# A change to a kernel

A Trainium2 kernel in raw Bass. Each change is traced through the code before it is run; then its result is given, and at the end why.

## The inputs

From the reference program:

~~~python
D_MODEL = 1024
BATCH = 1
SEQ = 256
DEPTH = 2
CHUNK = 64
Q_BLOCK = 128
HEAD_DIM = 64
N_HEADS_TOTAL = D_MODEL // HEAD_DIM
N_HEADS_B = N_HEADS_TOTAL // 4
N_HEADS_A = (N_HEADS_TOTAL - N_HEADS_B) // 2
N_HEADS_C = N_HEADS_TOTAL - N_HEADS_A - N_HEADS_B
DIFF_QK_DIM = HEAD_DIM // 2
DIFF_V_DIM = HEAD_DIM
WIDTH_A = N_HEADS_A * HEAD_DIM
WIDTH_B = N_HEADS_B * DIFF_V_DIM
WIDTH_C = N_HEADS_C * HEAD_DIM
B_QK_WIDTH = N_HEADS_B * 2 * DIFF_QK_DIM
D_MIX = WIDTH_A + WIDTH_B + WIDTH_C
IN_COLS = 3 * WIDTH_A + 2 * B_QK_WIDTH + WIDTH_B + 3 * WIDTH_C
LEFT_CHUNKS = 8
BAND = (LEFT_CHUNKS + 1) * CHUNK
REL_CLIP = 128
D_FF = 2816
NORM_EPS = 1e-6
NEG_INF = -1e30
FFN_RESIDUAL_WEIGHT = 0.5
MEM_LEN = 256
NSA_HEADS = 8
NSA_GROUPS = 2
NSA_HEAD_DIM = 64
CMP_BLOCK = 32
CMP_STRIDE = 16
CMP_HIDDEN = 4 * NSA_HEAD_DIM
SEL_BLOCK = 64
N_SEL = 16
WINDOW = 512
NSA_QBLOCK = 64
FORCE_SCORE = 1e4
GLA_HEADS = 4
GLA_HEAD_DK = 64
GLA_HEAD_DV = 128
GLA_RANK = 16
GLA_TAU = 16.0
def setup_inputs(seed=0):
    out = dict(first_inputs(seed))
    for name, value in second_inputs(seed + 1).items():
        if name != "x":
            out[name + "_2"] = value
    return out
def setup_inputs(seed=0):
    import zlib
    import numpy as np
    out = dict(_drawn_inputs(seed))
    spreads = {}
    factors = {'diff_lambda_q1': 3.687,
     'diff_lambda_k1': 8.0,
     'mem_2': 2.956,
     'ln_mix_2': 8.0,
     'b_merge_2': 8.0,
     'nsa_q_norm_2': 8.0,
     'nsa_k_norm_2': 8.0,
     'cmp_pe_2': 30.772,
     'gla_b_gate_2': 8.0,
     'gla_norm_2': 8.0,
     'mem_norm_2': 8.0,
     'mem_w_kv_2': 2.824,
     'mem_q_norm_2': 8.0,
     'mem_k_norm_2': 8.0,
     'ln_mlp_2': 5.934}
    for name, (base, spread) in spreads.items():
        noise = np.random.default_rng([zlib.crc32(name.encode()), seed]).standard_normal(out[name].shape)
        drawn = base * np.exp(spread * noise) if base else spread * noise
        out[name] = jnp.asarray(drawn.astype(out[name].dtype))
    for name, factor in factors.items():
        out[name] = (out[name] * factor).astype(out[name].dtype)
    return out
~~~

## The kernel

This version passes the check below. Parts that the changes do not touch are left out, as marked.

~~~python
import math
from collections import Counter
from contextlib import ExitStack
from dataclasses import dataclass
from typing import Any
import numpy as np
import concourse.bass as bass
from concourse import mybir
F32 = mybir.dt.float32
F32R = mybir.dt.float32r
BF16 = mybir.dt.bfloat16
I32 = mybir.dt.int32
# ... lines 13 to 16 left out
S = 256
MT = S // P
D = 1024
KD = D // P
L = 2
# ... lines 22 to 24 left out
PIECE = 1024
HEAD = P + 3 * L * KD
RING = 7
RING_HI = 5
FIRST_HALVES = 3
AHEAD = 4
D_FF = 2816
FFN_STRIPS = D_FF // 256
# ... lines 33 to 37 left out
FFN_PIECES = FFN_STRIPS * 6
PIECES1 = 2 * FFN_PIECES + COLS1 // 512 * 4 + KD
MLP_STRIPS = 4096 // 512
N_CMP = 15
PIECES2 = 2 * 4 + 13 * 4 + 12 + KD + MLP_STRIPS * 8
PIECES = L * (PIECES1 + PIECES2)
LEVELS = (128, 64, 32, 16, 8, 4, 2, 1)
SCORE, TURNED, OUT = (4, 5), 6, 7
# ... lines 46 to 48 left out
VALUE_COL = {"stick": [768, 896, 2048], "band": [2176, 2304, 2432]}
# ... lines 50 to 69 left out
def mix1_order():
# ... lines 71 to 74 left out
    for piece in pieces:
# ... lines 76 to 80 left out
        for step in MIX1_STEPS.get(piece, "").split():
            what, at = step.split(":")
            if what in ("take", "norm", "row"):
                order.append((what, int(at)))
            elif what == "qk":
                order.append((what, KINDS[at]))
            else:
                order.append((what, KINDS[at[0]], int(at[1])))
# ... lines 89 to 149 left out
class Memory:
# ... lines 151 to 154 left out
    lo: Any
    x: Any
    h_hi: Any
    h_lo: Any
# ... lines 159 to 176 left out
SEMAPHORES = (
    "hi", "lo", "half_hi", "half_lo", "used", "rows", "quarter",
# ... lines 179 to 199 left out
def memory(nc, T, stack):
    def sb(name, shape, dtype=F32):
        return stack.enter_context(nc.sbuf_tensor(name, list(shape), dtype))
    with nc.sbuf_tensor("raw", [P, RING, PIECE], F32) as raw:
        pass
    lo = sb("lo", [P, RING, PIECE], F32R)
    return Memory(
        nc=nc, T=T, raw=raw, lo=lo,
        h_hi=sb("h_hi", [P, KD, S], F32R),
        h_lo=sb("h_lo", [P, KD, S], F32R),
        hi=sb("hi", [P, RING_HI, PIECE], F32R),
# ... lines 211 to 224 left out
class Views:
    def __init__(self, M):
        big, special, extra, consts, small = M.big, M.special, M.extra, M.consts, M.small
        at = [0]
        def cell(n):
            at[0] += n
            assert at[0] <= 500, at
            return small[:, at[0] - n:at[0]]
        self.ident = consts[:, 0:P]
        self.pre1 = consts[:, P:HEAD].rearrange("p (l i k) -> p l i k", l=L, i=3)
# ... lines 235 to 259 left out
        self.pre2 = special[:, 5600:5648].rearrange("p (l i k) -> p l i k", l=L, i=3)
# ... lines 261 to 281 left out
        self.soft2 = [big[:, at:at + 1024].rearrange("p (b c) -> p b c", b=2) for at in (1024, 4096)]
# ... lines 283 to 309 left out
        self.w1 = [[a[:, at:at + 1024] for a, at in places] for places in (
# ... lines 311 to 317 left out
        self.decays = [big[:, at:at + 1024].rearrange("p (l t) -> p l t", l=4) for at in (4688, 5712)]
# ... lines 319 to 367 left out
def sp_program(M, V, sem, landed):
    sp, T = M.nc.sync, M.T
    n = Counter()
    def piece():
# ... lines 372 to 376 left out
        used = slice(0, 2 * half_width(c))
# ... lines 378 to 393 left out
        load(V.band, T["band"][layer])
        if layer == 0:
            load(V.mem_rows, T["mem"].rearrange("b (m p) d -> p (b m) d", p=P), "mem_rows")
    def second_mixer(layer):
        if layer == 0:
            sp.wait_ge(sem["xlo"], 8 * 3 * L)
            load(V.masks_flat, T["masks"], "masks")
        else:
            sp.wait_ge(sem["x"], 4 * (3 * L + 2 * layer - 1))
        for target, name in ((V.w2, "w2"), (V.w_gate, "w_gate"), (V.pe_rows, "pe"), (V.b_gate, "b_gate")):
            load(target, T[name][layer])
        load(V.gla_gain, T["gla_gain"][layer].rearrange("(p o) -> p o", o=1))
        load(V.mem_gain, T["mem_gain"][layer])
        for target, name in ((V.b_merge, "b_merge"), (V.gain12, "gain12")):
            load(target, T[name][layer].partition_broadcast(P))
        load(V.cmp_gain, T["cmp_gain"][layer].partition_broadcast(32))
        load(V.mem_turned, T["mem_turned"], "mem_in")
    def first_stage():
        n["piece"] += 1
        for i in range(2):
            sp.dma_start(V.first[i], T["first"][i]).then_inc(sem[f"first{i}"], 16)
        piece()
        sp.dma_start(V.x_turned, T["x_turned"]).then_inc(sem["x_turned"], 16)
        for _ in range(2):
            piece()
        for m in range(MT):
            if m:
                sp.wait_ge(sem["used"], 1)
                sp.wait_ge(sem["xlo"], 4)
            piece()
            sp.dma_start(M.x[:, m, :], T["x"].rearrange("b (m p) d -> p (b m) d", p=P)[:, m, :]).then_inc(
                sem[f"x_in{m}"], 16)
        load(M.consts[:, HEAD:], T["consts"][:, HEAD:], "const")
        load(V.pre2, T["pre2"].rearrange("l p i k -> p l i k"), "pre2")
        sp.wait_ge(sem["cells"], 1)
        for m in range(MT):
            load(V.pos_i[:, m:m + 1], T["positions"].rearrange("b (p o) -> p (b o)", o=1)[m * P:m * P + P, :], "rot")
        ends = T["positions"].rearrange("b (n t) -> (b n) t", t=16)
        for g in range(2):
            sp.dma_start(V.pos_i[16 * g:16 * g + 15, 2:3], ends[1:16, 15:16],
                         allow_slow_non_contiguous=True).then_inc(sem["rot"], 16)
        load(V.inv_freq, T["consts"][:, HEAD + 848:HEAD + 856], "rot")
    for layer in range(L):
        if layer == 0:
            first_stage()
        else:
            for _ in range(8):
                piece()
        first_mixer(layer)
        while n["piece"] < layer * PIECES1 + PIECES1 - FFN_PIECES + 8:
            piece()
        if layer == L - 1:
            second_mixer(0)
        while n["piece"] < (layer + 1) * PIECES1:
            piece()
    for layer in range(L):
        while n["piece"] < L * PIECES1 + layer * PIECES2 + 8:
            piece()
        for kv in range(2):
            if kv:
                sp.wait_ge(sem["z_nk"], layer + 1)
            for i, target in enumerate(V.w1[kv]):
                piece()
                sp.dma_start(target, T["w1"][layer, kv, i]).then_inc(sem[f"w1_{kv}"], 16)
        while n["piece"] < L * PIECES1 + (layer + 1) * PIECES2 - 8 * MLP_STRIPS + 8:
            piece()
        if layer + 1 < L:
            second_mixer(layer + 1)
        while n["piece"] < L * PIECES1 + (layer + 1) * PIECES2:
            piece()
def halves_before(s):
    gated = L * 2 * FFN_STRIPS
    return s if s < gated else gated + 2 * (s - gated)
def half_width(c):
    at = (c - L * PIECES1) % PIECES2 if c >= L * PIECES1 else 0
    z3 = 4 * STRIPS2.index("z3")
    return WIDTH_Z3 if z3 <= at < z3 + 4 else PIECE // 2
def in_mixer(c):
    block, at = divmod(c, PIECES1) if c < L * PIECES1 else divmod(c - L * PIECES1, PIECES2)
    if c < L * PIECES1:
# ... lines 474 to 483 stand in the diff
    pool = M.nc.gpsimd
    for c in range(FIRST_HALVES):
        for i in range(2):
            w = slice(512 * i, 512 * i + 512)
            raw = M.raw[:, c, w] if c else V.first_weights[i]
            pool.wait_ge(sem["hi" if i else "half_hi"], c + 1)
            pool.tensor_tensor(M.lo[:, c, w], raw, f32(M.hi[:, c, w]), ALU.subtract).then_inc(
                sem["lo"] if i else sem["half_lo"], 1)
    quarters = 0
    for c in range(FIRST_HALVES, PIECES):
        slot, slot_hi = c % RING, c % RING_HI
        pool.wait_ge(sem["hi"], c + 1)
        if by_halves(c):
            for i in range(2):
                w = slice(512 * i, 512 * i + 512)
                pool.tensor_tensor(M.lo[:, slot, w], M.raw[:, slot, w], f32(M.hi[:, slot_hi, w]),
                                   ALU.subtract).then_inc(sem["lo"] if i else sem["half_lo"], 1)
            continue
        parts = 4 if in_mixer(c) else 1
        if parts == 4:
            pool.wait_ge(sem["lo"], c)
        for i in range(parts):
            whole = 2 * half_width(c)
            w = slice(i * whole // parts, (i + 1) * whole // parts)
            t = pool.tensor_tensor(M.lo[:, slot, w], M.raw[:, slot, w], f32(M.hi[:, slot_hi, w]), ALU.subtract)
            if i == parts - 1:
                t.then_inc(sem["lo"], 1)
            elif c < L * PIECES1:
                t.then_inc(sem["quarter"], 1)
                quarters += 1
                pool.wait_ge(sem["quarter"], quarters)
def pe_program(M, V, sem):
    pe, psum, hi, lo = M.nc.tensor, M.psum, M.hi, M.lo
    h_hi, h_lo, y_hi, y_lo, soft, qT, kT = M.h_hi, M.h_lo, M.y_hi, M.y_lo, M.soft, M.qT, M.kT
    n = Counter()
    free = {0: None, 1: None, "turned": None, "out": None, "idle": None}
    def nxt(name, k=1):
        n[name] += k
        return n[name]
    def wait_free(bank):
        if free[bank]:
            pe.wait_ge(sem[free[bank][0]], free[bank][1])
    def product(out, lhs_hi, lhs_lo, rhs_hi, rhs_lo, start, stop):
# ... lines 527 to 539 stand in the diff
                t = product(psum[:, bank + m, 0:cols], a_hi[:, k, m * P:m * P + P], a_lo[:, k, m * P:m * P + P],
                            hi[:, slot_hi, w], lo[:, slot, w], k == 0, k == KD - 1)
        t.then_inc(sem["used"], 1)
    def turned_strip_piece(c, j, bank):
        pe.wait_ge(sem["lo"], c + 1)
        slot, slot_hi = c % RING, c % RING_HI
        for i in range(2):
            k = 2 * j + i
            for block in range(4):
                w = slice(512 * i + P * block, 512 * i + P * block + P)
                out = psum[:, bank + block // 2, block % 2 * S:block % 2 * S + S]
                pe.matmul(out, hi[:, slot_hi, w], h_hi[:, k, :], start=k == 0 and block % 2 == 0, stop=False,
                          skip_group_check=True)
                pe.matmul(out, hi[:, slot_hi, w], h_lo[:, k, :], start=False, stop=False, skip_group_check=True)
                t = pe.matmul(out, lo[:, slot, w], h_hi[:, k, :], start=False, stop=k == KD - 1, skip_group_check=True)
        t.then_inc(sem["used"], 1)
    def rows_tile(c, m, kt, a_hi, a_lo, banks, start, stop, between=lambda: None):
        slot, slot_hi = c % RING, c % RING_HI
        for i in range(2):
            if i:
                between()
            w = slice(i * 512, i * 512 + 512)
            t = product(psum[:, banks[m] + i, :], a_hi[:, kt, m * P:m * P + P], a_lo[:, kt, m * P:m * P + P],
# ... lines 563 to 584 stand in the diff
        t = rows_tile(c, m, kt, a_hi, a_lo, banks, False, stop, lambda: None if m else wait_right(c))
        if m:
            t.then_inc(sem["used"], 1)
        elif stop:
            t.then_inc(sem["f"], 1)
    def last_rows(c, kts, a_hi, a_lo, banks, turn, ylo={}):
        for m in range(MT):
            for i, kt in enumerate(kts):
                if m and i == len(kts) - 1 and turn:
                    turn()
                if m == 0 and i in ylo:
                    pe.wait_ge(sem["ylo"], ylo[i])
                half_rows(c + i, m, kt, a_hi, a_lo, banks, i == len(kts) - 1)
    def turned_tile(src, m, pairs, banks, ready, until):
        f = n["feats"]
        for pair in pairs:
            if ready and pair % 2 == 0:
                pe.wait_ge(sem[ready], until + 2 * m + pair // 2 + 1)
            if m:
                pe.wait_ge(sem["xlo"], 8 * f + pair + 1)
            for i in range(2):
                k = 2 * pair + i
                t = pe.transpose(psum[:, banks[pair], i * P:i * P + P], src[:, m, k * P:k * P + P], V.ident)
            t.then_inc(sem["xt"], 1)
    def enter(src, banks, ready, until, c, tile_piece, pair_of):
        f = n["feats"]
        for m in range(MT):
            for j in range(4):
                if m == 0:
                    wait_left(c + j)
                pe.wait_ge(sem["xlo"], 8 * f + 4 * m + pair_of(j) + 1)
                t = tile_piece(c + j, m, j)
                if m:
                    t.then_inc(sem["used"], 1)
                elif j > 1:
                    turned_tile(src, 1, range(2 * j - 4, 2 * j - 2), banks, ready, until)
        n["feats"] += 1
    def strip_tile(c, m, j):
        slot, slot_hi = c % RING, c % RING_HI
        for i in range(2):
            if i and m == 0:
                wait_right(c)
            k, w = 2 * j + i, slice(i * 512, i * 512 + 512)
            t = product(psum[:, m, :], h_hi[:, k, m * P:m * P + P], h_lo[:, k, m * P:m * P + P],
                        hi[:, slot_hi, w], lo[:, slot, w], k == 0, k == KD - 1)
        return t
    def turn_x(banks):
        stage = n["stage"]
        turned_tile(M.x, 0, range(4), banks, "x", 4 * (stage - 1))
    def enter_stage(c, banks):
        stage = n["stage"]
        n["stage"] += 1
        enter(M.x, banks, "x", 4 * (stage - 1), c, strip_tile, lambda j: j)
    def first_stage():
        def multiply_zeros(times):
            for _ in range(times):
                pe.matmul(psum[:, OUT, 0:P], M.big[:, 0:P], M.big[:, 0:P], start=True, stop=True)
        def first_piece():
            for k in range(2):
                w = slice(512 * k, 512 * k + 512)
                pe.wait_ge(sem["hi" if k else "half_hi"], 1)
                pe.wait_ge(sem["xhi"], k + 1)
                for m in range(MT):
                    pe.matmul(psum[:, m, :], h_hi[:, k, m * P:m * P + P], hi[:, 0, w], start=k == 0, stop=False)
                pe.wait_ge(sem["xlo"], k + 1)
                for m in range(MT):
                    pe.matmul(psum[:, m, :], h_lo[:, k, m * P:m * P + P], hi[:, 0, w], start=False, stop=False)
            for k in range(2):
                pe.wait_ge(sem["lo" if k else "half_lo"], 1)
                for m in range(MT):
                    t = pe.matmul(psum[:, m, :], h_hi[:, k, m * P:m * P + P], lo[:, 0, 512 * k:512 * k + 512],
                                  start=False, stop=False)
            t.then_inc(sem["used"], 1)
        def high_first(c, j, bank):
            slot, slot_hi = c % RING, c % RING_HI
            parts = [(2 * j + i, m, slice(512 * i, 512 * i + 512)) for i in range(2) for m in range(MT)]
            pe.wait_ge(sem["hi"], c + 1)
            for k, m, w in parts:
                if c == j and m == 0:
                    pe.wait_ge(sem["xhi"], k + 1)
                pe.matmul(psum[:, bank + m, :], h_hi[:, k, m * P:m * P + P], hi[:, slot_hi, w], start=k == 0, stop=False)
            for k, m, w in parts:
                if c == j and m == 0:
                    pe.wait_ge(sem["xlo"], k + 1)
                pe.matmul(psum[:, bank + m, :], h_lo[:, k, m * P:m * P + P], hi[:, slot_hi, w], start=False, stop=False)
            for k, m, w in parts:
                if c < FIRST_HALVES and k == 2 * j:
                    pe.wait_ge(sem["half_lo"], c + 1)
                else:
                    pe.wait_ge(sem["lo"], c + 1)
                t = pe.matmul(psum[:, bank + m, :], h_hi[:, k, m * P:m * P + P], lo[:, slot, w], start=False,
# ... lines 676 to 685 left out
    def feed_forward(c, strips, gated, n0, turn_next, begun=False):
        kts = 2 if gated else 4
        def project(c, s):
# ... lines 689 to 691 left out
            for j in range(4):
                strip_piece(c + j, j, h_hi, h_lo, 2 if second else 0)
# ... lines 694 to 710 left out
        def columns(m, i, half, stop=False):
            kt, w = order[i], slice(512 * half, 512 * half + 512)
            toks = slice(m * P, m * P + P)
            return product(psum[:, 4 + 2 * m + half, :], y_hi[:, kt, toks], y_lo[:, kt, toks], hi[:, (c + i) % RING_HI, w],
                           lo[:, (c + i) % RING, w], False, stop)
        if gated:
            pe.wait_ge(sem["ylo"], done - 1)
            for i in range(2):
                pe.wait_ge(sem["lo"], c + i + 1)
# ... lines 720 to 723 left out
            pe.wait_ge(sem["lo"], c + 4)
# ... lines 725 to 736 left out
        else:
# ... lines 738 to 741 left out
            for half in range(2):
                w = slice(512 * half, 512 * half + 512)
                for i, kt in enumerate(order):
                    t = product(psum[:, 6 + half, :], y_hi[:, kt, P:S], y_lo[:, kt, P:S], hi[:, (c + i) % RING_HI, w],
                                lo[:, (c + i) % RING, w], False, i == 3)
# ... lines 747 to 765 left out
    def causal_outs(first, v, col, start, at=(0, 1, 2)):
        for i in range(2):
            pe.wait_ge(sem["pt"], nxt("pt"))
        for block, toks in ((0, slice(0, P)), (1, slice(P, S)), (2, slice(P, S))):
            for g in range(2):
                t = pe.matmul(psum[64 * g:64 * g + 64, OUT, col + toks.start:col + toks.stop], v[g][:, block // 2, :],
                              soft[:, (first + g) % 2, 1, at[block] * P:at[block] * P + P], start=start and block < 2,
# ... lines 773 to 788 left out
    def mix1(layer, c0, turn_next):
        turned_qk = {}
        def diff_score(first, strip):
# ... lines 792 to 795 left out
            for m, (at, keys) in enumerate(DIFF_AT):
                for row in range(4):
                    r = slice(32 * row, 32 * row + 32)
                    bank = diff_banks(strip)[row // 2][row % 2]
                    t = pe.matmul(psum[:, bank, at:at + keys], qT[r, first // 2, m * P:m * P + P],
# ... lines 801 to 804 left out
        def diff_turn(h):
            pe.wait_ge(sem["prob"], nxt("prob", MT))
            wait_free("turned")
            for m, (at, keys) in enumerate(DIFF_AT):
                for col in range(0, keys, P):
                    t = pe.transpose(psum[:, TURNED, at + col:at + col + P], V.diff_soft[h % 2][m][:, 0, col:col + P],
# ... lines 811 to 856 left out
        def head_outs(kind, u):
            wait_free("out")
            at = VALUE_COL[kind][u // 2]
            causal_outs(0, [V.z1[:, :, at + 64 * g:at + 64 * g + 64] for g in range(2)], S * (u // 2 % 2), True,
                        (0, 2, 1) if kind == "stick" else (0, 1, 2))
            free["out"] = ("y1lo", nxt("y1lo"))
        for step in mix1_order():
            what = step[0]
            if what == "strip":
# ... lines 866 to 873 left out
                elif i:
                    strip_piece(c0 + 4 * i + j, j, h_hi, h_lo, 2 * (i % 2))
# ... lines 876 to 937 left out
    def mix2(layer, c0, turn_next):
# ... lines 939 to 974 left out
        def gla_score(hp, u, strip):
# ... lines 976 to 978 left out
            banks = idle_banks(strip) if part else SCORE
# ... lines 980 to 988 left out
            for hh, i in order:
# ... lines 990 to 1005 left out
                t = pe.matmul(psum[:, banks[hh], i * P:i * P + P], lhsT, rhs, start=True, stop=True,
# ... lines 1007 to 1129 left out
        for step in mix2_order():
            what = step[0]
            if what == "strip":
# ... lines 1133 to 1139 left out
                a_hi, a_lo = (y_hi, y_lo) if name in ("mk", "mv") else (h_hi, h_lo)
                if name == "mk" and j == 0:
                    pe.wait_ge(sem["par"], 16 * (9 * L + 9 * (layer + 1)))
                if i:
                    strip_piece(piece[step], j, a_hi, a_lo, 2 * (i % 2), layer if name == "mk" else None)
# ... lines 1145 to 1159 left out
                free["out"] = ("z_cmp", layer + 1)
            elif what == "windows":
                kv = step[1]
                pe.wait_ge(sem["doubled"], layer + 1)
                pe.wait_ge(sem["mlo"], 4 * layer + 2)
                wait_free(kv)
                for g in range(2):
                    for m in range(MT):
                        col = ((m * 2 + kv) * 2 + g) * 128
                        t = pe.transpose(psum[:, SCORE[kv], g * S + m * P:g * S + m * P + P],
                                         V.doubled[:, col:col + 128], V.ident)
                t.then_inc(sem["wt"], 1)
                free[kv] = ("wsum", nxt("wsum"))
            elif what == "mem" and step[1] == 8:
                pe.wait_ge(sem["z_mq"], layer + 1)
                pe.wait_ge(sem["gains"], layer + 1)
                turn_qk("mem_q")
                ready_qk["mem"] = n["qk"]
            elif what == "mem" and step[1] == 4:
                pe.wait_ge(sem["mkey"], layer + 1)
                turn_qk("mem_k")
            elif what == "mem_unit":
                t = step[1]
                if t < 4:
                    mem_score(t)
                if 0 <= t - 1 < 4:
                    turn_blocks((t - 1) % 2, [0, S, P, S + P])
                if 0 <= t - 2 < 4:
                    mem_out(t - 2)
            elif what == "gla":
                gla_step(step[1])
            elif what == "decay" and step[2] == 3:
                n["eb"] += 2
            elif what == "gla_unit":
                hp, m = step[1:]
                if m:
                    gla_out(hp, m - 1)
                if m < MT:
                    for u in (2 * m, 2 * m + 1):
                        gla_score(hp, u, strip_now)
            elif what == "nsa":
                nsa_step(step[1])
            elif what == "nsa_unit":
                t = step[1]
                if t in (0, 1, 3):
                    nsa_score(t)
                if t % 2 == 0 and t >= 4:
                    nsa_outs(t - 3)
                    if t + 1 < NSA_UNITS:
                        nsa_score(t + 1)
                if 0 <= t - 1 < NSA_UNITS:
                    nsa_turn(t - 1)
            elif what == "rows":
                b, i = step[1:]
                second, right = lambda: None, lambda m: None
                if b == 2 and i == 0:
                    wait_free("idle")
                    free["idle"] = None
                    evicted(len(names))
                    second = lambda: evicted(len(names) + 1)
                if b == 0 and i == 0:
                    pe.wait_ge(sem["branch"], 6 * layer + 1)
                    second = lambda: pe.wait_ge(sem["branch"], 6 * layer + 3)
                    right = lambda m: pe.wait_ge(sem["branch"], 6 * layer + 2 * m + 2)
                if b == 1 and i == 0:
                    for bank in (0, 1, "turned", "out"):
                        wait_free(bank)
                kt = Y2_TILE[b] + i
                pe.wait_ge(sem["y2lo"], 10 * layer + Y2_EVENT[kt])
                rows(piece[step], kt, y_hi, y_lo, ROWS2[b], i == 0, i == 3, second, right)
            elif what == "last_branch":
                kt = Y2_TILE[1] + 2
                pe.wait_ge(sem["y2lo"], 10 * layer + Y2_EVENT[kt + 1])
                for i in range(2):
                    half_rows(last_c + i, 0, kt + i, y_hi, y_lo, ROWS2[1], i == 1)
                half_rows(last_c, 1, kt, y_hi, y_lo, ROWS2[1], False)
                pe.wait_ge(sem["branch"], 6 * layer + 6)
                rows_tile(last_c + 1, 1, kt + 1, y_hi, y_lo, ROWS2[1], False, True,
                          lambda: turned_tile(V.merged, 0, range(2), (0, 1, 2, 3), "merged", 4 * layer)
                          ).then_inc(sem["used"], 1)
# ... lines 1240 to 1246 stand in the diff
        return c
    low, high = (2, 3, 4, 5), (4, 5, 6, 7)
    turn_low, turn_high = lambda: turn_x(low), lambda: turn_x(high)
    c = 0
    first_stage()
    for layer in range(L):
        if layer:
            enter_stage(c, low)
        c = feed_forward(c, FFN_STRIPS, True, 2 * layer * FFN_STRIPS, turn_low, layer == 0)
        pe.wait_ge(sem["const"], 16)
        enter_stage(c, low)
        c = mix1(layer, c, turn_high)
        enter_stage(c, high)
        c = feed_forward(c, FFN_STRIPS, True, (2 * layer + 1) * FFN_STRIPS, turn_low)
    for layer in range(L):
        enter_stage(c, low)
        c = mix2(layer, c, turn_low)
        enter_stage(c, low)
        c = feed_forward(c, MLP_STRIPS, False, 4 * FFN_STRIPS + layer * MLP_STRIPS, turn_low if layer < L - 1 else None)
    assert c == PIECES
def act_program(M, V, sem, landed):
    act, psum, T = M.nc.scalar, M.psum, M.T
    y_hi, soft = M.y_hi, M.soft
    n = Counter()
    pturn = {0: None, 1: None}
    def nxt(name, k=1):
        n[name] += k
        return n[name]
    def own(instruction):
        instruction.then_inc(sem["act"], 1)
        act.wait_ge(sem["act"], nxt("act"))
    def load(target, source, name="par", **how):
        act.dma_start(target, source, **how).then_inc(sem[name], 16)
    def exp_and_ln():
        act.preload_act_table_set("natural_log_exp_and_others")
    def round_piece(c):
        if c >= PIECES or c < n["rounded"]:
            return
        n["rounded"] = c + 1
        slot, slot_hi = c % RING, c % RING_HI
        act.wait_ge(landed[slot], 16 * (c // RING + (slot > 0)))
        if c >= RING_HI:
            act.wait_ge(sem["used"], c - RING_HI + 1)
        used = slice(0, 2 * half_width(c))
        act.activation(M.hi[:, slot_hi, used], M.raw[:, slot, used], ACT.Copy).then_inc(sem["hi"], 1)
    def rsqrt(cells, spare=None):
        v, t, y = cells
        act.wait_ge(sem["var"], nxt("var"))
        own(act.activation(t, spare[2] if spare else v, ACT.Ln))
        if spare:
            act.activation(y, t, ACT.Exp, scale=-0.5)
            y = spare[0]
        act.activation(y, t, ACT.Exp, scale=-0.5).then_inc(sem["guess"], 1)
        return nxt("rstd")
    def feature_tile(gain, out_hi, banks, m):
        toks = slice(m * P, m * P + P)
        for pair, bank in enumerate(banks):
            act.wait_ge(sem["xt"], 8 * (n["feats"] - 1) + 4 * m + pair + 1)
            for i in range(2):
                k = 2 * pair + i
                t = act.activation(out_hi[:, k, toks], psum[:, bank, i * P:i * P + P], ACT.Copy,
                                   scale=1.0 if gain is None else gain[:, k:k + 1])
            t.then_inc(sem["xhi"], 1)
        n["feats"] += m
    def features(gain, out_hi, banks, between=None, squares=None):
        for m in range(MT):
            feature_tile(gain, out_hi, banks, m)
            if m == 0 and between:
                between()
        for m in range(MT if squares else 0):
            squares(m)
    def x_features(gain, banks, between=None):
        stage = n["stage"]
        n["stage"] += 1
        def squares(m):
            act.wait_ge(sem["x"], 4 * stage - 2 + 2 * m)
            t = act.activation(V.work_sq[:, m, :], M.x[:, m, :], ACT.Square, accum_out=V.x_cells[0][:, m:m + 1])
            if m:
                t.then_inc(sem["ss"], 1)
        features(gain, M.h_hi, banks, between, squares)
# ... lines 1327 to 1337 left out
    def halves_squares(bank):
        left, right = V.f_left, V.f_right
# ... lines 1340 to 1344 left out
        act.activation(V.work_sq[:, 0, 512:D], psum[:, bank + 1, :], ACT.Square, accum_out=right).then_inc(sem["fss"], 1)
        act.wait_ge(sem["fss"], nxt("fss"))
        t, y = (a[:, 0:1] for a in V.f_cells[2:4])
        own(act.activation(t, right, ACT.Ln, scale=1.0 / D, bias=left))
        act.activation(y, t, ACT.Exp, scale=-0.5).then_inc(sem["fguess"], 1)
    def last_rows(c, n_kt, bank, norm, by_halves=False):
        round_piece(c + AHEAD)
        f = nxt("f")
        if by_halves:
# ... lines 1354 to 1439 left out
    def mix1(layer, c0, rstd):
# ... lines 1441 to 1449 left out
        def diff_exponentials(strip):
            done = nxt("mn", 4 * MT) - 4 * MT
            for head, banks in enumerate(diff_banks(strip)):
                for j in range(2):
                    for m, (at, keys) in enumerate(DIFF_AT):
# ... lines 1455 to 1457 left out
                        t = act.activation(psum[:, banks[1], at:at + keys] if j else prob, prob, ACT.Exp, scale=-1.0,
# ... lines 1459 to 1517 left out
    def mix2(layer, c0, rstd):
# ... lines 1519 to 1565 left out
        for step in mix2_order():
# ... lines 1567 to 1667 left out
            elif what == "last_branch":
                rest = last_rows(last_c, 2, 0, False)
                c = last_c + 2
                features(None, M.h_hi, (0, 1, 2, 3), rest)
# ... lines 1672 to 1697 left out
    def first_stage(gain):
# ... lines 1699 to 1701 left out
        def high(pair):
            for i in range(2):
                k = 2 * pair + i
                act.activation(M.h_hi[:, k, :], V.x_pairs[pair][:, i * S:i * S + S], ACT.Copy,
# ... lines 1706 to 1750 left out
    for layer in range(L):
# ... lines 1752 to 1761 left out
    for layer in range(L):
# ... lines 1763 to 1765 left out
        c, rest = feed_forward(c, MLP_STRIPS, False, 4 * FFN_STRIPS + layer * MLP_STRIPS, rstd)
    assert c == PIECES
    rows_out = T["out"].rearrange("b (m p) d -> p (b m) d", p=P)
    for m, w, done in ((0, slice(0, D), 2), (1, slice(0, 512), 3), (1, slice(512, D), 4)):
        act.wait_ge(sem["x"], 4 * (L * 5 - 1) + done)
        act.dma_start(rows_out[:, m, w], M.x[:, m, w]).then_inc(sem["stored"], 16)
    act.wait_ge(sem["stored"], 48)
def dve_program(M, V, sem):
# ... lines 1774 to 1809 left out
    def feature_tile(gain, out_hi, out_lo, banks, m):
        toks = slice(m * P, m * P + P)
        for pair, bank in enumerate(banks):
# ... lines 1813 to 1823 left out
    def features(gain, out_hi, out_lo, banks, between=None):
        for m in range(MT):
            feature_tile(gain, out_hi, out_lo, banks, m)
            if m == 0 and between:
                between()
    def x_features(gain, banks, between=None):
        features(gain, M.h_hi, M.h_lo, banks, between)
        dve.wait_ge(sem["ss"], nxt("ss"))
        return root(V.x_cells, D)
    def first_features(gain, banks):
        for pair, bank in enumerate(banks):
            dve.wait_ge(sem[("first0", "first1", "x_turned", "x_turned")[pair]], 16)
            own(dve.tensor_copy(psum[:, bank, :], V.x_pairs[pair]))
            for i in range(2):
                k = 2 * pair + i
                dve.wait_ge(sem["xhi"], nxt("xhi"))
                dve.scalar_tensor_tensor(M.h_lo[:, k, :], psum[:, bank, i * S:i * S + S], gain[:, k:k + 1],
                                         f32(M.h_hi[:, k, :]), ALU.mult, ALU.subtract).then_inc(sem["xlo"], 1)
# ... lines 1842 to 1865 left out
    def add_norm(gain, bank, by_halves=False):
        if by_halves:
# ... lines 1868 to 1972 left out
    def mix1(layer, c0, rstd):
# ... lines 1974 to 1976 left out
        def score(kind, u):
            if kind == "stick":
                n["score"] += 2
            elif kind == "diff":
                dve.wait_ge(sem["score"], nxt("score"))
                for head, banks in enumerate(diff_banks(strip_now)):
                    for m, (at, keys) in enumerate(DIFF_AT):
                        table = V.alibi[:, u + head, (1 - m) * P:(1 - m) * P + keys]
                        wait_used(prob_used, 2 * head + m)
                        for j, bank in enumerate(banks):
                            dve.tensor_tensor_reduce(V.diff_soft[head][m][:, 0, S * j:S * j + keys], psum[:, bank, at:at + keys],
# ... lines 1988 to 1992 left out
        def finish(kind, u):
# ... lines 1994 to 1996 left out
            elif kind == "diff":
                dve.wait_ge(sem["exp"], nxt("exp"))
                head, bank = u % 2, diff_banks(strip_now)[u % 2][1]
                for m, (at, keys) in enumerate(DIFF_AT):
# ... lines 2001 to 2008 left out
                    dve.scalar_tensor_tensor(prob, psum[:, bank, at:at + keys], ratio, prob, ALU.mult,
# ... lines 2010 to 2018 left out
        def turn(kind, u):
            slot = u % 2
            if kind == "diff":
                dve.wait_ge(sem["pturn"], nxt("pturn", MT))
                for m, (at, keys) in enumerate(DIFF_AT):
# ... lines 2024 to 2026 left out
                    dve.tensor_copy(V.diff_soft[u % 2][m][:, 1, 0:keys],
                                    psum[:, TURNED, at:at + keys]).then_inc(sem["pt"], 1)
# ... lines 2029 to 2101 left out
    def mix2(layer, c0, rstd):
# ... lines 2103 to 2338 left out
        def nsa_unit(t):
# ... lines 2340 to 2360 left out
            elif t < NSA_UNITS:
                j, b, g = (t - 1) // 4, (t - 1) // 2 % 2, (t - 1) % 2
                at = (1 + b) * 8 + 2 * j + g
                normalise(t % 2, SEG, [V.gates[:, m, at:at + 1] for m in range(MT)])
# ... lines 2365 to 2385 left out
        for step in mix2_order():
# ... lines 2387 to 2464 left out
            elif what == "last_branch":
# ... lines 2466 to 2471 left out
                features(None, M.h_hi, M.h_lo, (0, 1, 2, 3), second_tile)
# ... lines 2473 to 2518 left out
    def query_gain(layer, s):
        if s == 6:
            dve.wait_ge(sem["par"], 16 * (9 * L + 9 * (layer + 1)))
# ... lines 2522 to 2532 left out
    for layer in range(L):
# ... lines 2534 to 2542 left out
        c, rest = feed_forward(c, FFN_STRIPS, True, (2 * layer + 1) * FFN_STRIPS, rstd, V.post[2],
                               (lambda s: query_gain(0, s - 2)) if layer == L - 1 else None)
    dve.wait_ge(sem["pre2"], 16)
    for layer in range(L):
# ... lines 2547 to 2549 left out
        c, rest = feed_forward(c, MLP_STRIPS, False, 4 * FFN_STRIPS + layer * MLP_STRIPS, rstd, None,
                               (lambda s: query_gain(1, s)) if layer + 1 < L else None, layer == L - 1)
# ... lines 2552 to 2557 left out
        sem = {name: stack.enter_context(nc.semaphore("s_" + name)) for name in SEMAPHORES}
# ... lines 2559 to 2564 left out
def pieces_of(w, cols):
    K, N = w.shape
    per = PIECE // cols
    a = w.reshape(K // P // per, per, P, N // cols, cols)
    return a.transpose(3, 0, 2, 1, 4).reshape(-1, P, PIECE)
def narrow_pieces(w):
    pairs = w.reshape(KD // 2, 2, P, WIDTH_Z3).transpose(0, 2, 1, 3).reshape(-1, P, 2 * WIDTH_Z3)
    return np.pad(pairs, ((0, 0), (0, 0), (0, PIECE - 2 * WIDTH_Z3)))
def ffn_pieces(up, down, strips, rows_per):
    u = up.reshape(strips, 4, P, PIECE)
    d = down.reshape(strips, rows_per, P, PIECE)
# ... lines 2576 to 2582 left out
def stream_of(a):
    parts = []
    for l in range(L):
# ... lines 2586 to 2594 left out
    for l in range(L):
# ... lines 2596 to 2612 left out
        parts += [laid["rows", 1][2:], pieces_of(a["w_out_2"][l], 1024),
                  ffn_pieces(pieces_of(a["w_up_2"][l], 512), pieces_of(a["w_down_2"][l], 1024), MLP_STRIPS, 4)]
# ... lines 2615 to 2617 left out
def shape_constants():
# ... lines 2619 to 2644 left out
    lam = [0.8 - 0.6 * math.exp(-0.3 * l) for l in range(L)]
# ... lines 2646 to 2649 left out
def kernel(**inputs):
# ... lines 2651 to 2657 left out
    at = np.arange(S)[None, :] - np.arange(P)[:, None] + 127
    stream = stream_of(a)
    x_turned = a["x"][0].T.reshape(KD // 2, 2, P, S).transpose(0, 2, 1, 3).reshape(KD // 2, P, 2 * S)
    arrays = {
# ... lines 2662 to 2671 left out
        "band": np.ascontiguousarray(band[:, :, at].transpose(0, 2, 1, 3)),
        "pre2": np.stack([by_tile(a[n]) for n in ("ln_mix_2", "ln_mlp_2", "mem_norm_2")], 2),
        "w1": np.stack([np.stack([pieces_of(w, 256) for w in a["cmp_w1_2"][l]]) for l in range(L)]),
        "w2": np.ascontiguousarray(a["cmp_w2_2"].reshape(L, 2, 2, P, 64).transpose(0, 3, 1, 2, 4)),
        "w_gate": a["gla_w_gate_2"],
        "pe": np.ascontiguousarray(a["cmp_pe_2"].reshape(L, 2, 16, P).transpose(0, 3, 1, 2)),
        "b_gate": by_tile(a["gla_b_gate_2"]),
        "b_merge": a["b_merge_2"].reshape(L, -1),
# ... lines 2680 to 2693 left out
~~~

## The check

Each version is built for the chip and then run in the instruction-level simulator with its race detector on. The run must end, and the outputs must be finite and agree with the reference within bounds. A version can fail by a data race, a semaphore race, a deadlock, NaN or inf, wrong values, a read of memory that it has not written, or a refusal by the build. The simulator fills memory that was never written with NaN and refuses most reads of bytes that still belong to an earlier tile.

## Change 1, to the kernel above

~~~diff
--- before.py
+++ after.py
@@ -474,10 +474,7 @@
         return FFN_PIECES + 6 <= at < PIECES1 - FFN_PIECES - 4
     return 12 <= at < PIECES2 - 8 * MLP_STRIPS - KD - 4
 def by_halves(c):
-    if c < L * PIECES1:
-        return c % PIECES1 in (FFN_PIECES + 3, PIECES1 - FFN_PIECES + 3) or c > PIECES1 and c % PIECES1 == 3
-    at = (c - L * PIECES1) % PIECES2
-    return at in (3, PIECES2 - 8 * MLP_STRIPS - 1, PIECES2 - 8 * MLP_STRIPS + 3)
+    return c >= FIRST_HALVES and not in_mixer(c) and half_width(c) == PIECE // 2
 def halves_until(c):
     return FIRST_HALVES + sum(by_halves(i) for i in range(FIRST_HALVES, c + 1))
 def pool_program(M, V, sem):
@@ -527,13 +524,23 @@
         pe.matmul(out, lhs_hi, rhs_hi, start=start, stop=False)
         pe.matmul(out, lhs_hi, rhs_lo, start=False, stop=False)
         return pe.matmul(out, lhs_lo, rhs_hi, start=False, stop=stop)
+    def wait_left(c):
+        if by_halves(c):
+            pe.wait_ge(sem["half_lo"], halves_until(c))
+        else:
+            pe.wait_ge(sem["lo"], c + 1)
+    def wait_right(c):
+        if by_halves(c):
+            pe.wait_ge(sem["lo"], c + 1)
     def strip_piece(c, j, a_hi, a_lo, bank, memory=None):
-        pe.wait_ge(sem["lo"], c + 1)
+        wait_left(c)
         slot, slot_hi = c % RING, c % RING_HI
         cols = half_width(c)
         if memory is not None:
             pe.wait_ge(sem["mlo"], 4 * memory + j + 1)
         for i in range(2):
+            if i:
+                wait_right(c)
             k = 2 * j + i
             for m in range(MT):
                 w = slice(i * cols, i * cols + cols)
@@ -563,22 +570,18 @@
                         hi[:, slot_hi, w], lo[:, slot, w], start, stop)
         return t
     def rows(c, kt, a_hi, a_lo, banks, start, stop=False, second=lambda: None, right=lambda m: None):
-        pe.wait_ge(sem["lo"], c + 1)
+        def right_half(m):
+            if m == 0:
+                wait_right(c)
+            right(m)
+        wait_left(c)
         for m in range(MT):
             if m:
                 second()
-            t = rows_tile(c, m, kt, a_hi, a_lo, banks, start, stop, lambda: right(m))
+            t = rows_tile(c, m, kt, a_hi, a_lo, banks, start, stop, lambda: right_half(m))
             if stop and m == 0:
                 t.then_inc(sem["rows"], 1)
         t.then_inc(sem["used"], 1)
-    def wait_left(c):
-        if by_halves(c):
-            pe.wait_ge(sem["half_lo"], halves_until(c))
-        else:
-            pe.wait_ge(sem["lo"], c + 1)
-    def wait_right(c):
-        if by_halves(c):
-            pe.wait_ge(sem["lo"], c + 1)
     def half_rows(c, m, kt, a_hi, a_lo, banks, stop):
         if m == 0:
             wait_left(c)
@@ -1240,7 +1243,8 @@
                 c = last_c + 2
                 turned_tile(V.merged, 0, range(2, 4), (0, 1, 2, 3), "merged", 4 * layer)
                 enter(V.merged, (0, 1, 2, 3), "merged", 4 * layer, c,
-                      lambda cc, m, j: rows_tile(cc, m, j, h_hi, h_lo, (4, 6), j == 0, False), lambda j: j // 2)
+                      lambda cc, m, j: rows_tile(cc, m, j, h_hi, h_lo, (4, 6), j == 0, False,
+                                                 lambda: None if m else wait_right(cc)), lambda j: j // 2)
                 pe.wait_ge(sem["xlo"], 8 * n["feats"])
                 last_rows(c + 4, range(4, KD), h_hi, h_lo, (4, 6), turn_next)
                 c += KD
~~~

### Trace

**Step 1. The hunks.**
- `by_halves`: a short list of pieces becomes every piece with `c >= FIRST_HALVES`, outside the mixer, of half-width 512. It touches `half_lo`, `lo`, `halves_until` and the Pool loop.
- `wait_left` and `wait_right` move above `strip_piece`; their bodies are unchanged.
- `strip_piece`: `pe.wait_ge(sem["lo"], c + 1)` becomes `wait_left(c)`, with `wait_right(c)` before `i == 1`.
- `rows`: the same, with `right_half(m)` wrapping `right(m)`.
- The old helper definitions are removed.
- `last_branch`: the `rows_tile` lambda in `enter` gets a `between` that calls `wait_right(cc)` when `m == 0`.

**Step 2. Counts on the Pool.** Does `half_lo` agree with `halves_until`? Pieces 0, 1, 2 each give one `half_lo` and one `lo`, so both stand at 3. Piece 3 is outside the mixer (`at` = 3, lower bound `FFN_PIECES + 6` = 72), so it now goes by halves: `half_lo` reaches 4, then `lo` reaches 4. `halves_until(3)` is 3 + 1 = 4. Piece 71 is the last one before the first mixer: both stand at 72, and `halves_until(71)` = 3 + 69 = 72. Piece 72 is in the mixer and takes four parts, leaving `half_lo` at 72 and moving `lo` to 73. The next halved piece, at `PIECES1 - FFN_PIECES - 4`, brings `half_lo` to 73, and the sum also gives 73. One predicate drives both sides, and `lo` still rises once per piece, so every `c + 1` threshold holds.

**Step 3. The mixer's own wait.** Can `pool.wait_ge(sem["lo"], c)` at piece 72 hang after a halved piece 71? It needs `lo` at 72. The right half of 71 carries `then_inc(sem["lo"] if i else sem["half_lo"], 1)` with `i == 1`, so the increment is already issued ahead on the same queue. No hang arises.

**Step 4. Halved widths.** Do two 512 slices cover exactly what is consumed? `half_width(c) == PIECE // 2` is part of the predicate, so `z3` pieces are excluded. In the others `strip_piece` has `cols` = 512, so `i = 0` reads columns 0..511 and `i = 1` reads 512..1023. These are the Pool's slices. The operands are the `tensor_tensor` operands already used there, SBUF only, so the engine rules are kept.

**Step 5. Aliasing.** `raw` is released before `lo` is allocated, so the two appear to share bytes, and the Pool subtracts in place. Could the left half's write spoil the right half's input, or run ahead of ACT's read? The slices are disjoint. The Pool first passes `pool.wait_ge(sem["hi"], c + 1)`, and that increment belongs to the activation reading `M.raw[:, slot, used]`, the whole piece. Overwriting a slot that PE still reads is also excluded: ACT's rounding of `c` waits for `used >= c - 4`, so piece c−7, the slot's former owner, is finished. SP's reload lines inside `piece()` are left out; the change does not alter `used` or the count of `lo`.

**Step 6. Does the left wait cover `hi`?** `strip_piece` at `i = 0` reads `hi[:, slot_hi, 0:512]` with only `half_lo` waited. The Pool issues that left half after `hi >= c + 1`, so its increment carries ACT's write of all 1024 columns. `hi` is covered for both halves.

**Step 7. Each PE reader of a right half.** The question is whether any reader waits only on the left.
- `strip_piece`, for example c=8: `wait_left` gives `half_lo >= 9`; at `i = 1`, `wait_right` gives `lo >= 9`; both `m` follow each wait. Covered.
- `strip_tile`, through `enter`: `wait_left(c + j)` at `m == 0`, then `if i and m == 0: wait_right(c)`. The `m = 1` pass comes later on PE. Covered.
- `rows`: `rows_tile` calls `between()` only when `i`; `right_half(0)` waits for the right half before its first product, and `m = 1` follows. `right(m)` still runs for both `m`, so the `branch` waits are preserved.
- `half_rows`: `wait_left` at `m == 0`, and `lambda: None if m else wait_right(c)`. In `last_branch`, both `half_rows(last_c + i, 0, ...)` calls precede the `m = 1` calls, including the direct `rows_tile(last_c + 1, 1, ...)`.
- `enter` in `last_branch`: pieces `last_c + 2` to `last_c + 5` are outside the mixer, hence newly halved. Before the change only `wait_left` would have guarded them; the new `between` supplies `wait_right(cc)` with `cc` bound as an argument, so there is no late binding. Covered.
- `last_rows(c + 4, ...)` goes through `half_rows`. Covered.

**Step 8. Readers that wait on `lo` alone.** `columns` in the gated tail follows `pe.wait_ge(sem["lo"], c + i + 1)` and `high_first` at c = 3 follows `lo >= 4`; both also read the left half, whose increment is on `half_lo`. Does `lo` imply it? The Trainium skill's GPSIMD page warns that consecutive Pool instructions are no barrier between cores, but states that each core starts N+1 after its own share of N, and that an instruction completes only when all eight cores are done. So completion of the right half implies that each core finished the left half. The warning concerns another core's data read by the next Pool instruction, which does not happen here: the halves are independent. The unincremented quarters in the second mixer rest on the same completion rule. `turned_strip_piece` waits on `lo` too and closes likewise.

**Step 9. Left-out readers.** Lines 689–691, 720–741 and parts of `mix1` are not printed. The non-gated branch's first-token-tile waits cannot be read there. The printed helpers are safe; a hidden direct `rows_tile` after only `wait_left` would not be, but none is printed.

**Step 10. Ordering and names.** Is a semaphore race introduced? `half_lo` and `lo` have one incrementing engine each in the printed lines, and the Pool never waits on PE directly, so no new cycle forms: the added waits ask for increments that precede the former `lo` one. The moved helpers are defined in `pe_program` before any call, and `half_rows` still sees them. PSUM targets and the `start`/`stop` order of `product` are unchanged, so accumulation groups and values stay the same.

**Step 11. Weighing.** No fault is found in printed lines. The riskiest new access is the right half of `lo` for the four pieces entered in `last_branch`, closed by `lambda: None if m else wait_right(cc)`. Next is the left half read in `columns` under `lo` alone, closed by the Pool's per-core order and all-core completion. The remaining doubt is the unseen waits in `feed_forward`. The forecast is that the version passes.

Verdict before the run: it passes the check (chance of passing: 88 in 100).

### Result

The version passed the check. It also gave the right result on a Trainium2 chip.

## Why change 1 passed

A near version failed with a data race:

~~~text
RaceCondition: Single-core race (core 0)
READ(lo) without proper synchronization with prior op WRITE(lo) which is Pool instruction #1003, but this READ is only synchronized with Pool instructions through #1002.
Prior Instruction I-2982 :  PL TensorTensor out=[dt.float32r@lo_set+1536:[[7168, 128], [1, 512]]] in=[dt.float32@raw_set+1536:[[7168, 128], [1, 512]], dt.float32@hi_set+512:[[5120, 128], [1, 512]]] op=AluOpType.subtract  update:S[s_lo]++1
[cut]
~~~

From that version to this one:

~~~diff
--- before.py
+++ after.py
@@ -1244,5 +1244,6 @@
                 turned_tile(V.merged, 0, range(2, 4), (0, 1, 2, 3), "merged", 4 * layer)
                 enter(V.merged, (0, 1, 2, 3), "merged", 4 * layer, c,
-                      lambda cc, m, j: rows_tile(cc, m, j, h_hi, h_lo, (4, 6), j == 0, False), lambda j: j // 2)
+                      lambda cc, m, j: rows_tile(cc, m, j, h_hi, h_lo, (4, 6), j == 0, False,
+                                                 lambda: None if m else wait_right(cc)), lambda j: j // 2)
                 pe.wait_ge(sem["xlo"], 8 * n["feats"])
                 last_rows(c + 4, range(4, KD), h_hi, h_lo, (4, 6), turn_next)
~~~

Widening `by_halves` makes `lo` of every unmixed piece of half-width 512 arrive as two Pool writes: the left half raises `half_lo`, the right half raises `lo`. Every reader that now passes `wait_left(c)` holds only the left half, so it needs `wait_right(c)` before its `i == 1` product.

The easiest place to miss is the `enter` call in `last_branch`. There `enter` itself does `wait_left(c + j)`, while the tile function is a bare `rows_tile`, whose `between` defaults to doing nothing. The version keeps it right with `lambda: None if m else wait_right(cc)`; the `m = 1` pass comes later on PE.

The near version lacks exactly that argument. Its message names the unordered write: `lo_set+1536` with 512 columns is slot 1 (1024) plus 512, a right half, with `hi_set+512` and `update:S[s_lo]++1`. The read was covered only through Pool instruction #1002, likely the left half. The part of the message shown does not print the reader; likely it is this `rows_tile`, since the restored argument is the only difference.

The rule is the message's: a read must be synchronized with the write it consumes. The two increments come from the code. In the kernel before the change those pieces were not halved, so `wait_left` asked for `lo >= c + 1` and covered both halves.

The trace in hindsight. Step 7 decided it: it went through the printed right-half readers and named the `last_branch` lambda, the very line the near version lacks.

One slip, in step 10: "the added waits ask for increments that precede the former `lo` one". Only `wait_left` does; `wait_right` asks for `lo >= c + 1`, the same value as the old wait. There is still no cycle.

The recounts in steps 2, 3 and 5 hold: `halves_until(71)` is 3 + 69 = 72, and ACT's wait is `c - 4`.

Step 9 left the unprinted waits in `feed_forward` and `mix1` open. The pass settles them for the simulator, and the reported chip run gave the right result. Steps 5 and 8 also touched left-out lines, the reload in `piece()` and the caller of `high_first`.

To carry over. When one completion signal is split into a left and a right one, check each consumer that starts on the left signal for a wait on the right one before its second half, including tile functions passed as lambdas whose hook defaults to nothing.
